# A change to a kernel

A Trainium2 kernel in Tile. Each change is traced through the code before it is run; then its result is given, and at the end why.

## The inputs

From the reference program:

~~~python
D_MODEL = 1024
BATCH = 1
SEQ = 256
DEPTH = 1
HEAD_DIM = 64
N_HEADS_A = 8
N_HEADS_B = 8
D_A = N_HEADS_A * HEAD_DIM
D_B = N_HEADS_B * HEAD_DIM
N_IDX_HEADS = 8
IDX_DIM = 64
D_RNN = 512
N_RNN_BLOCKS = 8
RNN_BLOCK = D_RNN // N_RNN_BLOCKS
CONV_WIDTH = 4
LRU_C = 8.0
D_FF = 4 * D_MODEL
MOBA_BLOCK = 256
MOBA_TOPK = 3
DSA_MAX_TOPK = 256
Q_BLOCK = 128
N_BUCKETS = 32
MAX_DISTANCE = 128
N_BRANCHES = 3
N_ATTN_HEADS = N_HEADS_A + N_HEADS_B
EPS = 1e-6
NEG = -1e30
IN_SPLITS = (D_A, D_A, D_A,
             D_B, D_B, D_B,
             N_IDX_HEADS * IDX_DIM,
             IDX_DIM,
             N_IDX_HEADS,
             D_RNN, D_RNN,
             N_BRANCHES * D_MODEL)
D_IN = sum(IN_SPLITS)
IN_OFFSETS = tuple(int(o) for o in np.cumsum(IN_SPLITS)[:-1])
kernel_name = "hybrid_moba_dsa_rglru_block"
_drawn_inputs = setup_inputs
def setup_inputs(seed: int = 0) -> dict:
    key = jax.random.key(seed)
    ks = jax.random.split(key, 20)
    f32 = jnp.float32
    nrm = lambda k, shape, s: jax.random.normal(k, shape, f32) * s
    u = jax.random.uniform(ks[10], (DEPTH, D_RNN), f32, minval=0.9, maxval=0.999)
    a = u ** (1.0 / LRU_C)
    lam = jnp.log(a) - jnp.log1p(-a)
    return {
        "x": nrm(ks[0], (BATCH, SEQ, D_MODEL), 1.0),
        "rel_bias": nrm(ks[1], (N_BUCKETS, N_ATTN_HEADS), 0.5),
        "norm_mix_g": 1.0 + nrm(ks[2], (DEPTH, D_MODEL), 0.05),
        "w_in": nrm(ks[3], (DEPTH, D_MODEL, D_IN), D_MODEL ** -0.5),
        "conv_w": nrm(ks[4], (DEPTH, CONV_WIDTH, D_RNN), CONV_WIDTH ** -0.5),
        "conv_b": nrm(ks[5], (DEPTH, D_RNN), 0.02),
        "w_r": nrm(ks[6], (DEPTH, N_RNN_BLOCKS, RNN_BLOCK, RNN_BLOCK), RNN_BLOCK ** -0.5),
        "b_r": nrm(ks[7], (DEPTH, D_RNN), 0.1),
        "w_i": nrm(ks[8], (DEPTH, N_RNN_BLOCKS, RNN_BLOCK, RNN_BLOCK), RNN_BLOCK ** -0.5),
        "b_i": nrm(ks[9], (DEPTH, D_RNN), 0.1),
        "lru_lambda": lam,
        "w_pa": nrm(ks[11], (DEPTH, D_A, D_MODEL), D_A ** -0.5),
        "w_pb": nrm(ks[12], (DEPTH, D_B, D_MODEL), D_B ** -0.5),
        "w_pc": nrm(ks[13], (DEPTH, D_RNN, D_MODEL), D_RNN ** -0.5),
        "w_o": nrm(ks[14], (DEPTH, D_MODEL, D_MODEL), D_MODEL ** -0.5),
        "norm_mlp_g": 1.0 + nrm(ks[15], (DEPTH, D_MODEL), 0.05),
        "w_up": nrm(ks[16], (DEPTH, D_MODEL, D_FF), D_MODEL ** -0.5),
        "w_down": nrm(ks[17], (DEPTH, D_FF, D_MODEL), D_FF ** -0.5),
        "final_norm_g": 1.0 + nrm(ks[18], (D_MODEL,), 0.05),
    }
def setup_inputs(seed=0):
    import zlib
    import numpy as np
    out = dict(_drawn_inputs(seed))
    spreads = {}
    factors = {'b_r': 8.0, 'b_i': 7.72}
    for name, (base, spread) in spreads.items():
        noise = np.random.default_rng([zlib.crc32(name.encode()), seed]).standard_normal(out[name].shape)
        drawn = base * np.exp(spread * noise) if base else spread * noise
        out[name] = __import__('jax').numpy.asarray(drawn.astype(out[name].dtype))
    for name, factor in factors.items():
        out[name] = (out[name] * factor).astype(out[name].dtype)
    return out
~~~

## The kernel

This version passes the check below.

~~~python
import math
from contextlib import ExitStack
import numpy as np
import concourse.bass as bass
import concourse.tile as tile
from concourse import mybir
from concourse.masks import make_identity
from concourse._compat import with_exitstack
F32 = mybir.dt.float32
F32R = mybir.dt.float32r
AF = mybir.ActivationFunctionType
ALU = mybir.AluOpType
AX = mybir.AxisListType
PSUM = bass.MemoryType.PSUM
DRAM = bass.MemoryType.DRAM
P = 128
S = 256
DM = 1024
NH = 8
NEG = -1e30
GONE = -3e38
EPS = 1e-6
KEEP = 64
IDX_SCALE = float((8 ** -0.5) * (64 ** -0.5))
GELU_C = math.sqrt(2.0 / math.pi)
NB = 383
TOEP_W = 384
COPIES = 32
TOEP_H = COPIES * 386
C_GMIX, C_GMLP, C_CW, C_CB, C_BR, C_BI, C_LAM = 0, 8, 16, 32, 36, 40, 44
C_END = 48
WARM = (5, 0)
AHEAD = 400
EVAC = 3000
RAW_BUFS = 5
HL_BUFS = 6
@with_exitstack
def layer(ctx, tc, x, wts, kiwi, small, wri, rel_bias, onehot, gfin, out):
    nc = tc.nc
    const = ctx.enter_context(tc.tile_pool(name="const", bufs=1))
    wp = ctx.enter_context(tc.tile_pool(name="wp", bufs=2))
    u4 = ctx.enter_context(tc.tile_pool(name="u4", bufs=8))
    wk = ctx.enter_context(tc.tile_pool(name="wk", bufs=2))
    t2 = ctx.enter_context(tc.tile_pool(name="t2", bufs=7))
    t1 = ctx.enter_context(tc.tile_pool(name="t1", bufs=4))
    sm = ctx.enter_context(tc.tile_pool(name="sm", bufs=4))
    pacc = ctx.enter_context(tc.tile_pool(name="pacc", bufs=3, space=PSUM))
    patt = ctx.enter_context(tc.tile_pool(name="patt", bufs=2, space=PSUM))
    dpool = ctx.enter_context(tc.tile_pool(name="dpool", bufs=1, space=DRAM))
    def f(ap):
        return ap.bitcast(F32)
    def acc_tile(name):
        return pacc.tile([P, 512], F32, tag="acc", name=name)
    def att_tile(name, tag):
        return patt.tile([P, 512], F32, tag=tag, name=name, bufs=1 if tag == "y" else 2)
    def big(name, dt=F32):
        return u4.tile([P, 1024], dt, tag="u4", name=name)
    def side(name, dt=F32):
        return u4.tile([P, 1024], dt, tag="side", name=name, bufs=5)
    def tmp(name, n, dt=F32):
        if n <= 256:
            return t1.tile([P, 256], dt, tag="t1", name=name)[:, :n]
        return t2.tile([P, 512], dt, tag="t2", name=name)[:, :n]
    def prob(name, n, dt=F32R):
        k = 1 if n <= 256 else 2
        return (t1, t2)[k - 1].tile([P, 256 * k], dt, tag=f"p{k}", name=name, bufs=2)[:, :n]
    def tmp2(name, n, dt=F32):
        return tmp(name, 2 * n, dt).rearrange("p (j s) -> p j s", j=2)
    sp = const.tile([P, C_END], F32, name="sp")
    nc.scalar.dma_start(sp, small)
    xt = [const.tile([P, DM], F32, name=f"x{t}") for t in range(2)]
    for h in range(2):
        for t in range(2):
            s = slice(h * 512, (h + 1) * 512)
            nc.sync.dma_start(xt[t][:, s], x[t * P:(t + 1) * P, s])
    ident = const.tile([P, P], F32, name="ident")
    make_identity(nc, ident)
    mhalf = const.tile([P, 1], F32, name="mhalf")
    nc.gpsimd.memset(mhalf, -0.5)
    warm = att_tile("warm", "y")
    zero = tmp("zero", P)
    nc.vector.memset(zero, 0.0)
    def warm_up(n, src):
        for _ in range(n):
            nc.tensor.matmul(warm[:, :P], zero, src, start=True, stop=True)
    warm_up(WARM[0], zero)
    def split(hi, lo, raw):
        nc.scalar.activation(hi, raw, AF.Copy)
        nc.vector.tensor_sub(lo, raw, f(hi))
    def load(i, n=1024):
        r = []
        for j in range(2):
            raw = wp.tile([P, 1024], F32, tag="raw", name=f"raw{i}_{j}", bufs=RAW_BUFS)
            for o in range(0, 1024, n):
                nc.sync.dma_start(raw[:, o:o + n], wts[i, :, j * 1024 + o:j * 1024 + o + n])
            r.append((raw, *(wp.tile([P, 1024], F32R, tag=p, name=f"{p}{i}_{j}", bufs=HL_BUFS) for p in ("hi", "lo"))))
        return r
    next_tile = [0]
    loaded = {}
    def weights():
        i = next_tile[0]
        next_tile[0] += 1
        if i not in loaded:
            with tc.high_priority(offset=AHEAD):
                loaded[i] = load(i)
                for raw, hi, lo in loaded[i]:
                    split(hi, lo, raw)
        return [w[1:] for w in loaded.pop(i)]
    def rstd_of(r, v, name):
        y = sm.tile([P, 1], F32, name=f"y_{name}", tag="y")
        nc.gpsimd.tensor_tensor(y, v, mhalf, op=ALU.pow)
        b = sm.tile([P, 1], F32, name=f"b_{name}", tag="b")
        nc.vector.scalar_tensor_tensor(b, y, v, y, op0=ALU.mult, op1=ALU.mult)
        nc.vector.tensor_scalar(b, b, -0.5, 1.5, op0=ALU.mult, op1=ALU.add)
        nc.vector.tensor_mul(r, y, b)
    def ssq_of(a, name, with_dve=True):
        q = sm.tile([P, 2], F32, name=f"q_{name}", tag="q")
        for h in range(2):
            s = slice(h * 512, (h + 1) * 512)
            scr = tmp(f"scr_{name}{h}", 512)
            if h == 0 or not with_dve:
                nc.scalar.activation(scr, a[:, s], AF.Square, accum_out=q[:, h:h + 1])
            else:
                nc.vector.tensor_tensor_reduce(scr, a[:, s], a[:, s], 1.0, 0.0, ALU.mult, ALU.add, q[:, 1:2])
        ssq = sm.tile([P, 1], F32, name=f"ssq_{name}", tag="ssq")
        nc.vector.tensor_add(ssq, q[:, 0:1], q[:, 1:2])
        return ssq
    def to_features(ps, src):
        for c in range(4):
            nc.tensor.transpose(ps[:, c * P:(c + 1) * P], src[:, c * P:(c + 1) * P], ident)
    def features_hi(ps, t, gcol, xh, h, on_dve=False):
        for c in range(4):
            k = 4 * h + c
            g = sp[:, gcol + k:gcol + k + 1]
            if on_dve:
                nc.vector.tensor_scalar_mul(xh[:, k, t * P:(t + 1) * P], ps[:, c * P:(c + 1) * P], g)
            else:
                nc.scalar.activation(xh[:, k, t * P:(t + 1) * P], ps[:, c * P:(c + 1) * P], AF.Copy, scale=g)
    def features_lo(ps, t, gcol, xh, xl, h):
        for c in range(4):
            k = 4 * h + c
            d = slice(t * P, (t + 1) * P)
            nc.vector.scalar_tensor_tensor(xl[:, k, d], ps[:, c * P:(c + 1) * P], sp[:, gcol + k:gcol + k + 1],
                                           f(xh[:, k, d]), op0=ALU.mult, op1=ALU.subtract)
    PASSES = ((0, 0), (0, 1), (1, 0))
    def fmajor(ps, w, xx, nk=8, ks=None):
        part, ks = ks is not None, ks or range(nk)
        pv = ps.rearrange("p (c t) -> p c t", c=2)
        for c in range(2):
            ww = [z.rearrange("p (k c) -> p k c", c=P) for z in w[c]]
            for n, (a, b) in enumerate(PASSES):
                for k in ks:
                    nc.tensor.matmul(pv[:, c, :], ww[a][:, k, :], xx[b][:, k, :],
                                     start=(n == 0 and k == 0 and (c == 0 or not part)),
                                     stop=(n == 2 and k == nk - 1 and (c == 1 or not part)))
    def tmajor(ps, w, xx, t, k0, nk, first, last):
        ww = [z.rearrange("p (k c) -> p k c", k=nk) for z in w]
        d = slice(t * P, (t + 1) * P)
        for n, (a, b) in enumerate(PASSES):
            for k in range(nk):
                nc.tensor.matmul(ps, xx[b][:, k0 + k, d], ww[a][:, k, :], start=(first and n == 0 and k == 0),
                                 stop=(last and n == 2 and k == nk - 1))
    xnh = const.tile([P, 8, S], F32R, name="xnh", tag="xnh")
    xnl = const.tile([P, 8, S], F32R, name="xnl", tag="xnl")
    xn = (xnh, xnl)
    w0 = load(0, 512)
    loaded[1] = load(1)
    kw = big("kw")
    nc.sync.dma_start(kw, kiwi)
    tp = {(t, h): att_tile(f"tp{t}{h}", "lt"[t]) for t in range(2) for h in range(2)}
    for h in range(2):
        for t in range(2):
            src = xt[t][:, h * 512:(h + 1) * 512]
            to_features(tp[t, h], src)
            warm_up(WARM[1], src[:, :P])
    ps_q0 = acc_tile("ps_qi0")
    with tc.manual_schedule(engines={mybir.EngineType.Activation, mybir.EngineType.DVE, mybir.EngineType.Pool}):
        pieces = [[z[:, o:o + 512] for z in w0[j]] for j in range(2) for o in (0, 512)]
        def piece_hi(i):
            nc.scalar.activation(pieces[i][1], pieces[i][0], AF.Copy)
            if i < 2:
                nc.gpsimd.tensor_sub(pieces[i][2], pieces[i][0], f(pieces[i][1]))
        features_hi(tp[0, 0], 0, C_GMIX, xnh, 0)
        features_hi(tp[1, 0], 1, C_GMIX, xnh, 0, on_dve=True)
        features_lo(tp[0, 0], 0, C_GMIX, xnh, xnl, 0)
        features_hi(tp[0, 1], 0, C_GMIX, xnh, 1)
        features_hi(tp[1, 1], 1, C_GMIX, xnh, 1, on_dve=True)
        for i in range(4):
            piece_hi(i)
        features_lo(tp[1, 0], 1, C_GMIX, xnh, xnl, 0)
        features_lo(tp[0, 1], 0, C_GMIX, xnh, xnl, 1)
        features_lo(tp[1, 1], 1, C_GMIX, xnh, xnl, 1)
        for raw, hi, lo in pieces[2:]:
            nc.vector.tensor_sub(lo, raw, f(hi))
        for j, (raw, hi, lo) in enumerate(loaded[1]):
            nc.scalar.activation(hi, raw, AF.Copy)
            (nc.gpsimd, nc.vector)[j].tensor_sub(lo, raw, f(hi))
        ssq1 = [ssq_of(xt[t], f"n1{t}", False) for t in range(2)]
    pv = ps_q0.rearrange("p (c t) -> p c t", c=2)
    for n, (a, b) in enumerate(((0, 0), (1, 0), (0, 1))):
        for c in range(2):
            ww = w0[c][1 + a].rearrange("p (k c) -> p k c", c=P)
            for k in range(8):
                nc.tensor.matmul(pv[:, c, :], ww[:, k, :], xn[b][:, k, :], start=(n == 0 and c == 0 and k == 0),
                                 stop=(n == 2 and c == 1 and k == 7))
    next_tile[0] = 1
    def first_factors():
        ones = tmp("ones", P)
        nc.gpsimd.memset(ones, 1.0)
        rr = const.tile([P, S], F32, name="rr")
        rr8 = const.tile([P, S], F32, name="rr8")
        r1 = []
        ps = acc_tile("ps_rr")
        for t in range(2):
            v = sm.tile([P, 1], F32, name=f"v1{t}", tag="v")
            nc.vector.tensor_scalar(v, ssq1[t], 1.0 / DM, EPS, op0=ALU.mult, op1=ALU.add)
            r = const.tile([P, 1], F32, name=f"r1{t}")
            rstd_of(r, v, f"n1{t}")
            dg = tmp(f"dg{t}", P)
            nc.vector.tensor_scalar_mul(dg, ident, r)
            nc.tensor.matmul(ps[:, t * P:(t + 1) * P], ones, dg, start=True, stop=True)
            r1.append(r)
        nc.scalar.activation(rr, ps[:, :S], AF.Copy)
        nc.scalar.activation(rr8, ps[:, :S], AF.Copy, scale=0.125)
        return r1, rr, rr8
    cmask = const.tile([P, P], F32, name="cmask")
    nc.gpsimd.memset(cmask, 0.0)
    nc.gpsimd.affine_select(out=cmask, in_=cmask, compare_op=ALU.is_ge, fill=NEG,
                            base=0, pattern=[[-1, P]], channel_multiplier=1)
    def times(dst, ps, row):
        with tc.high_priority(offset=EVAC):
            nc.vector.tensor_mul(dst, ps.rearrange("p (c t) -> p c t", c=2), row[:, None, :].to_broadcast([P, 2, S]))
    def project_f(name, row):
        dst = big(name).rearrange("p (c t) -> p c t", c=4)
        for h in range(2):
            ps = acc_tile(f"ps_{name}{h}")
            fmajor(ps, weights(), xn)
            times(dst[:, 2 * h:2 * h + 2, :], ps, row)
        return dst
    qi = big("qi").rearrange("p (c t) -> p c t", c=4)
    for h in range(2):
        ps = ps_q0
        if h == 1:
            ps = acc_tile("ps_qi1")
            fmajor(ps, weights(), xn)
        nc.scalar.activation(qi[:, 2 * h:2 * h + 2, :], ps.rearrange("p (c t) -> p c t", c=2), AF.Copy)
    r1, rr, rr8 = first_factors()
    tab = const.tile([33, 16], F32, name="tab")
    nc.vector.memset(tab, NEG)
    nc.sync.dma_start(tab[:32, :], rel_bias)
    oh = tmp("oh", 384)[:33]
    nc.sync.dma_start(oh, onehot)
    psr = acc_tile("psr")
    nc.tensor.matmul(psr[:16, :384], tab, oh, start=True, stop=True)
    rrow = tmp("rrow", 384)[:16]
    nc.vector.tensor_copy(rrow, psr[:16, :384])
    toep = dpool.tile([16, TOEP_H], F32, name="toep")
    nc.gpsimd.dma_start(
        bass.AP(tensor=toep.tensor, offset=toep.offset, ap=[[TOEP_H, 16], [TOEP_W + 1, COPIES], [1, NB]]),
        rrow[:, None, :NB].to_broadcast([16, COPIES, NB]))
    def load_bias(h0, name):
        b = wk.tile([P, 4, S], F32, name=name, tag="bias")
        for p in range(0, P, COPIES):
            nc.gpsimd.dma_start(b[p:p + COPIES], bass.AP(tensor=toep.tensor, offset=toep.offset + h0 * TOEP_H + 127 - p,
                                                         ap=[[TOEP_W, COPIES], [TOEP_H, 4], [1, S]]))
        return b
    kwh, kwl = (z.rearrange("p (k c) -> p k c", c=P) for z in (big("kwh", F32R), big("kwl", F32R)))
    split(kwh, kwl, kw.rearrange("p (k c) -> p k c", c=P))
    ps = acc_tile("ps_kw")
    for n, (a, b) in enumerate(PASSES):
        for k in range(8):
            nc.tensor.matmul(ps[:, :S], (kwh, kwl)[a][:, k, :], xn[b][:, k, :], start=(n == 0 and k == 0),
                             stop=(n == 2 and k == 7))
    ki2 = const.tile([P, S], F32, name="ki2")
    wif = tmp("wif", S)
    for o in (0, 64):
        nc.vector.tensor_mul(ki2[o:o + 64], ps[:64, :S], rr[:64])
    nc.vector.tensor_copy(wif[64:], ps[64:, :S])
    wi = const.tile([P, 2, 8], F32, name="wi")
    pt = att_tile("pt_wi", "y")
    for t in range(2):
        nc.tensor.transpose(pt[:, t * 64:(t + 1) * 64], wif[64:, t * P:(t + 1) * P], ident[64:, 64:])
    for t in range(2):
        nc.vector.tensor_scalar(wi[:, t, :], pt[:, t * 64:t * 64 + 8], r1[t], r1[t], op0=ALU.mult, op1=ALU.mult)
    def pair_logits(q, k, c, name):
        ls = []
        for j in range(2):
            r = slice(64 * j, 64 * j + 64)
            kk = k[r] if len(k.shape) == 2 else k[r, c, :]
            l = att_tile(f"l{j}_{name}", "l")
            nc.tensor.matmul(l[:, :S], q[r, c, P:], kk, start=True, stop=True)
            nc.tensor.matmul(l[:, S:S + P], q[r, c, :P], kk[:, :P], start=True, stop=True)
            ls.append(l)
        return [(l[:, S:S + P], l[:, :S], l[:, :S + P]) for l in ls]
    sc = [const.tile([P, P], F32, name="sc0"), const.tile([P, S], F32, name="sc1")]
    for c in range(4):
        ls = pair_logits(qi, ki2, c, f"i{c}")
        for j in range(2):
            h = 2 * c + j
            rl = tmp(f"rl{h}", 512)
            nc.scalar.activation(rl[:, :S + P], ls[j][2], AF.Relu)
            for t, r in enumerate((rl[:, S:S + P], rl[:, :S])):
                w = wi[:, t, h:h + 1]
                if h == 0:
                    nc.vector.tensor_scalar_mul(sc[t], r, w)
                else:
                    nc.vector.scalar_tensor_tensor(sc[t], r, w, sc[t], op0=ALU.mult, op1=ALU.add)
    kmask = []
    for t in range(2):
        n = P * (t + 1)
        if t == 1:
            nc.vector.tensor_scalar_mul(sc[t][:, :P], sc[t][:, :P], IDX_SCALE)
        nc.vector.scalar_tensor_tensor(sc[t][:, n - P:], sc[t][:, n - P:], IDX_SCALE, cmask, op0=ALU.mult, op1=ALU.add)
        cur = sc[t]
        for i in range(KEEP // 8):
            m8 = sm.tile([P, 8], F32, name=f"m8_{t}{i}", tag="m8")
            nc.vector.max(m8, cur)
            nxt = tmp(f"mr{t}{i}", n)
            nc.vector.match_replace(nxt, m8, cur, GONE)
            cur = nxt
        km = const.tile([P, n], F32, name=f"km{t}")
        nc.vector.tensor_scalar(km, cur, -2e38, NEG, op0=ALU.is_gt, op1=ALU.mult)
        kmask.append(km)
    lam = sp[:, C_LAM:C_LAM + 4]
    def tiny(name):
        return sm.tile([P, 4], F32, name=name, tag=name, bufs=1)
    sab, se, s2, ss, sq_, sp8, sp4 = (tiny(n) for n in ("sab", "se", "s2", "ss", "sq_", "sp8", "sp4"))
    nc.scalar.activation(sab, lam, AF.Abs)
    nc.scalar.activation(se, sab, AF.Exp, scale=-1.0)
    nc.gpsimd.tensor_scalar_add(s2, se, 2.0)
    nc.vector.reciprocal(s2, s2)
    nc.gpsimd.tensor_mul(ss, se, s2)
    nc.gpsimd.tensor_mul(sq_, ss, ss)
    nc.gpsimd.memset(sp8, 2.0 / 17.0)
    for d in (15, 13, 11, 9, 7, 5, 3, 1):
        nc.gpsimd.tensor_mul(sp8, sp8, sq_)
        nc.gpsimd.tensor_scalar_add(sp8, sp8, 2.0 / d)
    nc.gpsimd.tensor_mul(sp8, sp8, ss)
    nc.gpsimd.tensor_scalar(s2, lam, -1.0, 0.0, op0=ALU.mult, op1=ALU.max)
    nc.gpsimd.tensor_add(sp8, sp8, s2)
    nc.gpsimd.tensor_scalar_mul(sp4, sp8, 4.0)
    nc.gpsimd.tensor_scalar_mul(sp8, sp8, -4.0)
    hb = sm.tile([P, 8], F32, name="hb", tag="hb", bufs=1)
    nc.gpsimd.tensor_scalar_mul(hb, sp[:, C_BR:C_BR + 8], 0.5)
    wrt = big("wrt").rearrange("p (c d) -> p c d", c=8)
    nc.sync.dma_start(wrt, wri)
    xp = wk.tile([P, 4, S + 3], F32, name="xp", bufs=1)
    nc.gpsimd.memset(xp[:, :, :3], 0.0)
    for h in range(2):
        ps = acc_tile(f"ps_xc{h}")
        fmajor(ps, weights(), xn)
        times(xp[:, 2 * h:2 * h + 2, 3:], ps, rr)
    xc = side("xc").rearrange("p (c t) -> p c t", c=4)
    for c in range(4):
        w = [sp[:, C_CW + 4 * c + i:C_CW + 4 * c + i + 1] for i in range(4)]
        nc.scalar.activation(xc[:, c, :], xp[:, c, 0:S], AF.Identity, scale=w[0],
                             bias=sp[:, C_CB + c:C_CB + c + 1])
        for i in range(1, 4):
            nc.vector.scalar_tensor_tensor(xc[:, c, :], xp[:, c, i:i + S], w[i], xc[:, c, :],
                                           op0=ALU.mult, op1=ALU.add)
    rt, it, av, tv = (side(n).rearrange("p (c t) -> p c t", c=4) for n in ("rt", "it", "av", "tv"))
    for c in range(4):
        ps = att_tile(f"ps_ri{c}", "t")
        nc.tensor.matmul(ps[:, :S], wrt[:, c, :], xc[:, c, :], start=True, stop=True)
        nc.tensor.matmul(ps[:, S:], wrt[:, 4 + c, :], xc[:, c, :], start=True, stop=True)
        nc.scalar.activation(rt[:, c, :], ps[:, :S], AF.Tanh, scale=0.5, bias=hb[:, c:c + 1])
        nc.scalar.activation(it[:, c, :], ps[:, S:], AF.Tanh, scale=0.5, bias=hb[:, 4 + c:5 + c])
        nc.scalar.activation(av[:, c, :], rt[:, c, :], AF.Exp, scale=sp8[:, c:c + 1], bias=sp8[:, c:c + 1])
        nc.scalar.activation(tv[:, c, :], rt[:, c, :], AF.Tanh, scale=sp4[:, c:c + 1], bias=sp4[:, c:c + 1])
    nc.scalar.activation(rt, av, AF.Square)
    nc.vector.scalar_tensor_tensor(it, it, 1.0, xc, op0=ALU.add, op1=ALU.mult)
    nc.vector.scalar_tensor_tensor(tv, rt, 1.0, tv, op0=ALU.add, op1=ALU.mult)
    nc.scalar.activation(tv, tv, AF.Sqrt, scale=0.25)
    nc.vector.tensor_mul(it, it, tv)
    hs = xc
    for c in range(4):
        nc.vector.tensor_tensor_scan(hs[:, c, :], av[:, c, :], it[:, c, :], 0.0, op0=ALU.mult, op1=ALU.add)
    yc = [side("ych", F32R).rearrange("p (c t) -> p c t", c=4), side("ycl", F32R).rearrange("p (c t) -> p c t", c=4)]
    for h in range(2):
        ps = acc_tile(f"ps_yc{h}")
        fmajor(ps, weights(), xn)
        y1 = tmp(f"y1{h}", 512)
        y2 = tmp(f"y2{h}", 512)
        times(y1.rearrange("p (c t) -> p c t", c=2), ps, rr)
        nc.scalar.activation(y2, y1, AF.Square)
        nc.vector.tensor_scalar(y2, y2, 0.044715, 1.0, op0=ALU.mult, op1=ALU.add)
        nc.vector.tensor_mul(y2, y2, y1)
        nc.scalar.activation(y2, y2, AF.Tanh, scale=GELU_C)
        nc.vector.scalar_tensor_tensor(y2, y2, 1.0, y1, op0=ALU.add, op1=ALU.mult)
        hv = hs[:, 2 * h:2 * h + 2, :].rearrange("p c t -> p (c t)")
        nc.vector.scalar_tensor_tensor(y2, y2, 0.5, hv, op0=ALU.mult, op1=ALU.mult)
        ch = yc[0][:, 2 * h:2 * h + 2, :].rearrange("p c t -> p (c t)")
        cl = yc[1][:, 2 * h:2 * h + 2, :].rearrange("p c t -> p (c t)")
        nc.scalar.activation(ch, y2, AF.Copy)
        nc.vector.tensor_sub(cl, y2, f(ch))
    def project_v(name):
        vh, vl = big(name + "h", F32R), big(name + "l", F32R)
        w = [weights(), weights()]
        for t in range(2):
            ps = acc_tile(f"ps_{name}{t}")
            for h in range(2):
                for i in range(2):
                    tmajor(ps, w[h][i], xn, t, 4 * h + 2 * i, 2, h == 0 and i == 0, h == 1 and i == 1)
            s = slice(t * 512, (t + 1) * 512)
            with tc.high_priority(offset=EVAC):
                nc.scalar.activation(vh[:, s], ps, AF.Copy, scale=r1[t])
                nc.vector.scalar_tensor_tensor(vl[:, s], ps, r1[t], f(vh[:, s]), op0=ALU.mult, op1=ALU.subtract)
        return vh, vl
    def attention(q, k, v, h0, masks, name):
        yh, yl = (const.tile([P, 1024], F32R, name=f"y{p}{name}") for p in "hl")
        bias = None
        nxt = pair_logits(q, k, 0, f"{name}0")
        for c in range(4):
            if c % 2 == 0:
                bias = load_bias(h0 + 2 * c, f"bias{name}{c}")
            ls = nxt
            pr = []
            for t in range(2):
                n = P * (t + 1)
                bt = bias[:, 2 * (c % 2):2 * (c % 2) + 2, S - n:]
                if masks is not None:
                    b2 = tmp2(f"b2{name}{c}{t}", n)
                    nc.vector.tensor_add(b2, bt, masks[t][:, None, :].to_broadcast([P, 2, n]))
                    bt = b2
                z = tmp2(f"z{name}{c}{t}", n)
                mx = sm.tile([P, 2], F32, name=f"mx{name}{c}{t}", tag="mx")
                for j in range(2):
                    nc.vector.tensor_tensor_reduce(z[:, j, :], ls[j][t], bt[:, j, :], 1.0, -3.4e38,
                                                   ALU.add, ALU.max, mx[:, j:j + 1])
                nm = sm.tile([P, 2], F32, name=f"nm{name}{c}{t}", tag="nm")
                nc.vector.tensor_scalar_mul(nm, mx, -1.0)
                e = tmp2(f"e{name}{c}{t}", n)
                su = sm.tile([P, 2], F32, name=f"su{name}{c}{t}", tag="su")
                for j in range(2):
                    nc.scalar.activation(e[:, j, :], z[:, j, :], AF.Exp, bias=nm[:, j:j + 1],
                                         accum_out=su[:, j:j + 1])
                rs = sm.tile([P, 2], F32, name=f"rs{name}{c}{t}", tag="rs")
                nc.vector.reciprocal(rs, su)
                for j in range(2):
                    nc.vector.tensor_scalar_mul(e[:, j, :], e[:, j, :], rs[:, j:j + 1])
                pr.append(e)
            if c < 3:
                nxt = pair_logits(q, k, c + 1, f"{name}{c + 1}")
            t0 = att_tile(f"t0{name}{c}", "t")
            t0v = t0.rearrange("p (j t) -> p j t", j=2)
            t1 = att_tile(f"t1{name}{c}", "t")
            for j in range(2):
                nc.tensor.transpose(t0v[:, j, :P], pr[0][:, j, :], ident)
                nc.tensor.transpose(t0v[:, j, P:], pr[1][:, j, :P], ident)
                nc.tensor.transpose(t1[:, j * P:(j + 1) * P], pr[1][:, j, P:], ident)
            p0h = prob(f"p0h{name}{c}", 512)
            p0l = prob(f"p0l{name}{c}", 512)
            p1h = prob(f"p1h{name}{c}", 256)
            p1l = prob(f"p1l{name}{c}", 256)
            nc.scalar.activation(p0h, t0, AF.Copy)
            nc.vector.tensor_sub(p0l, t0, f(p0h))
            nc.scalar.activation(p1h, t1[:, :256], AF.Copy)
            nc.vector.tensor_sub(p1l, t1[:, :256], f(p1h))
            y = att_tile(f"y{name}{c}", "y")
            yv = y.rearrange("p (j t) -> p j t", j=2)
            vs = [[z[:, s * 512 + c * P:s * 512 + (c + 1) * P] for z in v] for s in range(2)]
            nc.tensor.matmul(y, vs[0][0], p0h, start=True, stop=False)
            nc.tensor.matmul(y, vs[0][0], p0l, start=False, stop=False)
            nc.tensor.matmul(y, vs[0][1], p0h, start=False, stop=False)
            for n, (a, b) in enumerate(((0, p1h), (0, p1l), (1, p1h))):
                nc.tensor.matmul(yv[:, :, P:], vs[1][a], b.rearrange("p (j t) -> p j t", j=2),
                                 start=False, stop=(n == 2))
            for j in range(2):
                r = slice(64 * j, 64 * j + 64)
                d = slice(c * S, (c + 1) * S)
                nc.scalar.activation(yh[r, d], yv[r, j, :], AF.Copy)
                nc.vector.tensor_sub(yl[r, d], yv[r, j, :], f(yh[r, d]))
        return [z.rearrange("p (c t) -> p c t", c=4) for z in (yh, yl)]
    vb = project_v("vb")
    kb = project_f("kb", rr)
    qb = project_f("qb", rr8)
    yb = attention(qb, kb, vb, NH, kmask, "b")
    va = project_v("va")
    ka = project_f("ka", rr)
    qa = project_f("qa", rr8)
    ya = attention(qa, ka, va, 0, None, "a")
    mg = [[], []]
    half = []
    for d2 in range(2):
        gt = [side(f"gt{b}{d2}") for b in range(3)]
        for d in range(2 * d2, 2 * d2 + 2):
            for b in range(3):
                ps = acc_tile(f"ps_g{b}{d}")
                fmajor(ps, weights(), xn)
                g = gt[b][:, (d % 2) * 512:(d % 2 + 1) * 512]
                times(g.rearrange("p (c t) -> p c t", c=2), ps, rr)
                nc.scalar.activation(g, g, AF.Tanh, scale=0.5)
        for p in range(2):
            mg[p].append(big(f"m{'hl'[p]}{d2}", F32R))
        for d in range(2 * d2, 2 * d2 + 2):
            mm = tmp(f"mm{d}", 512)
            dd = slice((d % 2) * 512, (d % 2 + 1) * 512)
            for n, (b, yv) in enumerate(((1, yb), (2, yc), (0, ya))):
                if not half:
                    half = weights()
                hi, lo = half.pop(0)
                ps = acc_tile(f"ps_p{b}{d}")
                fmajor(ps, [(hi[:, c * 512:(c + 1) * 512], lo[:, c * 512:(c + 1) * 512]) for c in range(2)], yv, nk=4)
                g = gt[b][:, dd]
                if n == 0:
                    nc.vector.scalar_tensor_tensor(mm, g, 1.0, ps, op0=ALU.add, op1=ALU.mult)
                else:
                    m2 = tmp(f"m2{b}{d}", 512)
                    nc.vector.scalar_tensor_tensor(m2, g, 1.0, ps, op0=ALU.add, op1=ALU.mult)
                    nc.vector.tensor_add(mm, mm, m2)
            dh, dl = (mg[p][d2][:, dd] for p in range(2))
            nc.scalar.activation(dh, mm, AF.Copy, scale=0.5)
            nc.vector.scalar_tensor_tensor(dl, mm, 0.5, f(dh), op0=ALU.mult, op1=ALU.subtract)
    x2h = const.tile([P, 8, S], F32R, name="x2h", tag="xnh")
    x2l = const.tile([P, 8, S], F32R, name="x2l", tag="xnl")
    po = {(t, h): att_tile(f"po{t}{h}", "lt"[h]) for t in range(2) for h in range(2)}
    mv = [[mg[p][kk].rearrange("p (c t) -> p c t", c=4) for p in range(2)] for kk in range(2)]
    def output(t, h, kk, w):
        for i in range(2):
            tmajor(po[t, h], w[2 * kk + i], mv[kk], t, 2 * i, 2, kk == 0 and i == 0, kk == 1 and i == 1)
    def residual(t, h):
        s = slice(h * 512, (h + 1) * 512)
        with tc.high_priority(offset=EVAC):
            nc.vector.tensor_add(xt[t][:, s], xt[t][:, s], po[t, h])
        ps = acc_tile(f"tp2{t}{h}")
        to_features(ps, xt[t][:, s])
        with tc.high_priority(offset=EVAC):
            features_hi(ps, t, C_GMLP, x2h, h)
            features_lo(ps, t, C_GMLP, x2h, x2l, h)
    w = weights() + weights()
    for kk in range(2):
        for t in range(2):
            output(t, 0, kk, w)
    w = weights() + weights()
    for t in range(2):
        residual(t, 0)
        for kk in range(2):
            output(t, 1, kk, w)
    residual(0, 1)
    first = [(acc_tile(f"ps_up{g}"), weights()) for g in range(2)]
    for ps, w in first:
        fmajor(ps, w, (x2h, x2l), ks=range(4))
    residual(1, 1)
    for ps, w in first:
        fmajor(ps, w, (x2h, x2l), ks=range(4, 8))
    gf = big("gf")
    nc.sync.dma_start(gf, gfin.to_broadcast([P, DM]))
    pd = {(t, h): att_tile(f"pd{t}{h}", "lt"[h]) for t in range(2) for h in range(2)}
    NG, LAG = 16, 2
    def squares(g, ps):
        r = prob(f"r{g}", 512, F32)
        nc.scalar.activation(r, ps, AF.Relu)
        hh, hl = tmp(f"hh{g}", 512, F32R), tmp(f"hl{g}", 512, F32R)
        nc.scalar.activation(hh, r, AF.Square)
        nc.vector.tensor_mul(r, r, r)
        nc.vector.tensor_sub(hl, r, f(hh))
        return [z.rearrange("p (c t) -> p c t", c=2) for z in (hh, hl)]
    def down(g, t, h):
        s = slice(h * 512, (h + 1) * 512)
        d = slice(t * P, (t + 1) * P)
        for c in range(2):
            for m, (a, b) in enumerate(PASSES):
                nc.tensor.matmul(pd[t, h], hid[g][b][:, c, d], w_down[g][c][a][:, s],
                                 start=(g == 0 and c == 0 and m == 0), stop=(g == NG - 1 and c == 1 and m == 2))
    hid, w_down = {}, {}
    for g in range(NG):
        if g < 2:
            ps = first[g][0]
        else:
            ps = acc_tile(f"ps_up{g}")
            fmajor(ps, weights(), (x2h, x2l))
        hid[g] = squares(g, ps)
        if g >= LAG:
            w_down[g - LAG] = weights()
            for t in range(2):
                for h in range(2):
                    down(g - LAG, t, h)
    for g in range(NG - LAG, NG):
        w_down[g] = weights()
    for t in range(2):
        for h in range(2):
            for g in range(NG - LAG, NG):
                down(g, t, h)
    r2 = []
    for t in range(2):
        v = sm.tile([P, 1], F32, name=f"v2{t}", tag="v")
        nc.vector.tensor_scalar(v, ssq_of(xt[t], f"n2{t}", False), 1.0 / DM, EPS, op0=ALU.mult, op1=ALU.add)
        r = const.tile([P, 1], F32, name=f"r2{t}")
        nc.vector.reciprocal(r, v)
        nc.scalar.activation(v, v, AF.Sqrt)
        r2.append(r)
    for t in range(2):
        xh = [xt[t][:, h * 512:(h + 1) * 512] for h in range(2)]
        gh = [gf[:, h * 512:(h + 1) * 512] for h in range(2)]
        q = sm.tile([P, 3], F32, name=f"qf{t}", tag="qf")
        nc.vector.scalar_tensor_tensor(xh[0], pd[t, 0], r2[t], xh[0], op0=ALU.mult, op1=ALU.add)
        nc.scalar.activation(tmp(f"sf0{t}", 512), xh[0], AF.Square, accum_out=q[:, 0:1])
        b0 = sm.tile([P, 1], F32, name=f"b0{t}", tag="b0")
        nc.vector.tensor_scalar(b0, q[:, 0:1], 1.0 / DM, EPS, op0=ALU.mult, op1=ALU.add)
        xg = tmp(f"xg{t}", 512)
        nc.vector.tensor_mul(xg, xh[0], gh[0])
        nc.vector.scalar_tensor_tensor(xh[1], pd[t, 1], r2[t], xh[1], op0=ALU.mult, op1=ALU.add)
        nc.vector.tensor_tensor_reduce(tmp(f"sf1{t}", 512), xh[1], xh[1], 1.0, 0.0, ALU.mult, ALU.add, q[:, 1:2])
        xg1 = tmp(f"xg1{t}", 512)
        nc.vector.tensor_mul(xg1, xh[1], gh[1])
        sd = sm.tile([P, 1], F32, name=f"sd{t}", tag="sd")
        nc.scalar.activation(sd, q[:, 1:2], AF.Sqrt, scale=1.0 / DM, bias=b0)
        r = sm.tile([P, 1], F32, name=f"rf{t}", tag="rf")
        nc.vector.reciprocal(r, sd)
        o = big(f"o{t}")
        nc.scalar.activation(o[:, :512], xg, AF.Copy, scale=r)
        nc.vector.tensor_scalar_mul(o[:, 512:], xg1, r)
        nc.sync.dma_start(out[t * P:(t + 1) * P, :], o)
def _fm(w):
    k, n = w.shape
    return w.reshape(k // P, P, n).transpose(1, 0, 2).reshape(P, (k // P) * n)
def _fm2(w):
    return np.concatenate([_fm(w[:, :P]), _fm(w[:, P:])], axis=1)
def _weight_tiles(w_in, w_pa, w_pb, w_pc, w_o, w_up, w_down):
    tiles = []
    def fm(w):
        for j in range(w.shape[1] // 256):
            tiles.append(_fm2(w[:, j * 256:(j + 1) * 256]))
    def tm(w):
        for j in range(w.shape[1] // 512):
            for h in range(2):
                tiles.append(_fm(w[h * 512:(h + 1) * 512, j * 512:(j + 1) * 512]))
    def col(o):
        return w_in[:, o:o + 512]
    fm(col(3072))
    fm(col(3656)), fm(col(4168))
    tm(col(2560)), fm(col(2048)), fm(col(1536))
    tm(col(1024)), fm(col(512)), fm(col(0))
    for d2 in range(2):
        for d in range(2 * d2, 2 * d2 + 2):
            for b in range(3):
                fm(w_in[:, 4680 + b * 1024 + d * 256:4680 + b * 1024 + (d + 1) * 256])
        halves = [_fm2(w[:, d * 256:(d + 1) * 256]) for d in (2 * d2, 2 * d2 + 1) for w in (w_pb, w_pc, w_pa)]
        for j in range(0, 6, 2):
            tiles.append(np.concatenate(halves[j:j + 2], axis=1))
    tm(w_o)
    up = [_fm2(w_up[:, g * 256:(g + 1) * 256]) for g in range(16)]
    down = [_fm(w_down[g * 256:(g + 1) * 256, :]) for g in range(16)]
    tiles += up[:2]
    for g in range(2, 16):
        tiles += [up[g], down[g - 2]]
    tiles += down[14:]
    return np.ascontiguousarray(np.stack(tiles))
def _onehot():
    d = 255 - np.arange(384)
    n = np.maximum(d, 0)
    large = 16 + (np.log(np.maximum(n, 1) / 16.0) / math.log(128 / 16) * 16).astype(np.int64)
    bucket = np.where(n < 16, n, np.minimum(large, 31))
    bucket = np.where(d < 0, 32, bucket)
    return (np.arange(33)[:, None] == bucket[None, :]).astype(np.float32)
def _cols(v):
    return v.reshape(-1, P).T
def _blockdiag(w):
    o = np.zeros((P, 4, P), w.dtype)
    for b in range(8):
        r = slice(64 * (b % 2), 64 * (b % 2) + 64)
        o[r, b // 2, r] = w[b]
    return o
def kernel(**inputs):
    import concourse.bacc as bacc
    from concourse.bass_utils import run_bass_kernel_spmd
    i = {k: np.asarray(v) for k, v in inputs.items()}
    cw = i["conv_w"][0]
    small = np.concatenate(
        [_cols(i["norm_mix_g"][0]), _cols(i["norm_mlp_g"][0]),
         cw.reshape(4, 4, P).transpose(2, 1, 0).reshape(P, 16),
         _cols(i["conv_b"][0]), _cols(i["b_r"][0]), _cols(i["b_i"][0]), _cols(i["lru_lambda"][0])], axis=1)
    w_in = i["w_in"][0]
    arrays = {
        "x": i["x"][0],
        "wts": _weight_tiles(w_in, i["w_pa"][0], i["w_pb"][0], i["w_pc"][0], i["w_o"][0],
                             i["w_up"][0], i["w_down"][0]),
        "kiwi": _fm(np.concatenate([w_in[:, 3584:3656], np.zeros((DM, 56), w_in.dtype)], axis=1)),
        "small": small,
        "wri": np.concatenate([_blockdiag(i["w_r"][0]), _blockdiag(i["w_i"][0])], axis=1),
        "rel_bias": i["rel_bias"],
        "onehot": _onehot(),
        "gfin": i["final_norm_g"].reshape(1, DM),
    }
    arrays = {k: np.ascontiguousarray(v) for k, v in arrays.items()}
    nc = bacc.Bacc("TRN2", target_bir_lowering=False, num_devices=1)
    args = [nc.dram_tensor(k, v.shape, mybir.dt.from_np(v.dtype), kind="ExternalInput").ap()
            for k, v in arrays.items()]
    args.append(nc.dram_tensor("out", (S, DM), F32, kind="ExternalOutput").ap())
    with tile.TileContext(nc, schedule_with_timeline_sim=True) as tc:
        layer(tc, *args)
    r = run_bass_kernel_spmd(nc, [arrays], core_ids=[0])
    return r.results[0]["out"].reshape(1, S, DM)
~~~

## The check

Each version is built for the chip and then run in the instruction-level simulator with its race detector on. The run must end, and the outputs must be finite and agree with the reference within bounds. A version can fail by a data race, a semaphore race, a deadlock, NaN or inf, wrong values, a read of memory that it has not written, or a refusal by the build. The simulator fills memory that was never written with NaN and refuses most reads of bytes that still belong to an earlier tile. Tile gives a tile its slot at its first write; tiles of one tag take their slots in the order in which the code first writes them, while other ready work may be reordered; a deadlock over slots is found when the kernel is built.

## Change 1, to the kernel above

~~~diff
--- before.py
+++ after.py
@@ -64,6 +64,8 @@
     def prob(name, n, dt=F32R):
         k = 1 if n <= 256 else 2
         return (t1, t2)[k - 1].tile([P, 256 * k], dt, tag=f"p{k}", name=name, bufs=2)[:, :n]
+    def queries(name):
+        return t1.tile([P, S], F32R, tag="qs", name=name)
     def tmp2(name, n, dt=F32):
         return tmp(name, 2 * n, dt).rearrange("p (j s) -> p j s", j=2)
     sp = const.tile([P, C_END], F32, name="sp")
@@ -77,6 +79,8 @@
     make_identity(nc, ident)
     mhalf = const.tile([P, 1], F32, name="mhalf")
     nc.gpsimd.memset(mhalf, -0.5)
+    zcol = const.tile([P, 1], F32, name="zcol")
+    nc.gpsimd.memset(zcol, 0.0)
     warm = att_tile("warm", "y")
     zero = tmp("zero", P)
     nc.vector.memset(zero, 0.0)
@@ -237,13 +241,13 @@
             fmajor(ps, weights(), xn)
             times(dst[:, 2 * h:2 * h + 2, :], ps, row)
         return dst
-    qi = big("qi").rearrange("p (c t) -> p c t", c=4)
+    qi = [big(f"qi{p}", F32R).rearrange("p (c t) -> p c t", c=4) for p in "hl"]
     for h in range(2):
         ps = ps_q0
         if h == 1:
             ps = acc_tile("ps_qi1")
             fmajor(ps, weights(), xn)
-        nc.scalar.activation(qi[:, 2 * h:2 * h + 2, :], ps.rearrange("p (c t) -> p c t", c=2), AF.Copy)
+        split(qi[0][:, 2 * h:2 * h + 2, :], qi[1][:, 2 * h:2 * h + 2, :], ps.rearrange("p (c t) -> p c t", c=2))
     r1, rr, rr8 = first_factors()
     tab = const.tile([33, 16], F32, name="tab")
     nc.vector.memset(tab, NEG)
@@ -271,7 +275,7 @@
         for k in range(8):
             nc.tensor.matmul(ps[:, :S], (kwh, kwl)[a][:, k, :], xn[b][:, k, :], start=(n == 0 and k == 0),
                              stop=(n == 2 and k == 7))
-    ki2 = const.tile([P, S], F32, name="ki2")
+    ki2 = tmp("ki2", S)
     wif = tmp("wif", S)
     for o in (0, 64):
         nc.vector.tensor_mul(ki2[o:o + 64], ps[:64, :S], rr[:64])
@@ -282,24 +286,38 @@
         nc.tensor.transpose(pt[:, t * 64:(t + 1) * 64], wif[64:, t * P:(t + 1) * P], ident[64:, 64:])
     for t in range(2):
         nc.vector.tensor_scalar(wi[:, t, :], pt[:, t * 64:t * 64 + 8], r1[t], r1[t], op0=ALU.mult, op1=ALU.mult)
-    def pair_logits(q, k, c, name):
-        ls = []
+    keys = const.tile([P, 2, 2, 2, S], F32R, name="keys")
+    for j in range(2):
+        r = slice(64 * j, 64 * j + 64)
+        for i in range(2):
+            nc.gpsimd.tensor_copy(keys[r, i, :, 1 - j, :], zcol[r, None, :].to_broadcast([64, 2, S]))
+    keys = [[keys[:, i, p] for p in range(2)] for i in range(2)]
+    def pair_keys(i, k):
         for j in range(2):
             r = slice(64 * j, 64 * j + 64)
-            kk = k[r] if len(k.shape) == 2 else k[r, c, :]
-            l = att_tile(f"l{j}_{name}", "l")
-            nc.tensor.matmul(l[:, :S], q[r, c, P:], kk, start=True, stop=True)
-            nc.tensor.matmul(l[:, S:S + P], q[r, c, :P], kk[:, :P], start=True, stop=True)
-            ls.append(l)
-        return [(l[:, S:S + P], l[:, :S], l[:, :S + P]) for l in ls]
+            nc.scalar.activation(keys[i][0][r, j, :], k[r], AF.Copy)
+            nc.gpsimd.tensor_sub(keys[i][1][r, j, :], k[r], f(keys[i][0][r, j, :]))
+    def pair_logits(q, i, name):
+        ls = []
+        for t in range(2):
+            n = P * (t + 1)
+            l = att_tile(f"l{t}_{name}", "l")
+            for m, (a, b) in enumerate(PASSES):
+                nc.tensor.matmul(l[:, :2 * n], q[a][:, t * P:(t + 1) * P], keys[i][b][:, :, :n],
+                                 start=(m == 0), stop=(m == 2))
+            ls.append(l[:, :2 * n])
+        return ls
     sc = [const.tile([P, P], F32, name="sc0"), const.tile([P, S], F32, name="sc1")]
+    pair_keys(0, ki2)
     for c in range(4):
-        ls = pair_logits(qi, ki2, c, f"i{c}")
-        for j in range(2):
-            h = 2 * c + j
-            rl = tmp(f"rl{h}", 512)
-            nc.scalar.activation(rl[:, :S + P], ls[j][2], AF.Relu)
-            for t, r in enumerate((rl[:, S:S + P], rl[:, :S])):
+        ls = pair_logits([z[:, c, :] for z in qi], 0, f"i{c}")
+        for t in range(2):
+            n = P * (t + 1)
+            rl = tmp(f"rl{c}{t}", 2 * n)
+            nc.scalar.activation(rl, ls[t], AF.Relu)
+            for j in range(2):
+                h = 2 * c + j
+                r = rl[:, j * n:(j + 1) * n]
                 w = wi[:, t, h:h + 1]
                 if h == 0:
                     nc.vector.tensor_scalar_mul(sc[t], r, w)
@@ -344,7 +362,7 @@
     nc.gpsimd.tensor_scalar_mul(hb, sp[:, C_BR:C_BR + 8], 0.5)
     wrt = big("wrt").rearrange("p (c d) -> p c d", c=8)
     nc.sync.dma_start(wrt, wri)
-    xp = wk.tile([P, 4, S + 3], F32, name="xp", bufs=1)
+    xp = wk.tile([P, 4, S + 3], F32, name="xp", tag="bias")
     nc.gpsimd.memset(xp[:, :, :3], 0.0)
     for h in range(2):
         ps = acc_tile(f"ps_xc{h}")
@@ -406,14 +424,23 @@
                 nc.scalar.activation(vh[:, s], ps, AF.Copy, scale=r1[t])
                 nc.vector.scalar_tensor_tensor(vl[:, s], ps, r1[t], f(vh[:, s]), op0=ALU.mult, op1=ALU.subtract)
         return vh, vl
-    def attention(q, k, v, h0, masks, name):
-        yh, yl = (const.tile([P, 1024], F32R, name=f"y{p}{name}") for p in "hl")
+    def attention(q, k, v, h0, masks, name, pool):
+        yh, yl = (pool.tile([P, 1024], F32R, name=f"y{p}{name}", **({"tag": "u4"} if pool is u4 else {})) for p in "hl")
         bias = None
-        nxt = pair_logits(q, k, 0, f"{name}0")
+        def pair(c):
+            pair_keys(c % 2, k[:, c, :])
+            qs = [queries(f"q{p}{name}{c}") for p in "hl"]
+            nc.scalar.activation(qs[0], q[:, c, :], AF.Copy)
+            nc.gpsimd.tensor_sub(qs[1], q[:, c, :], f(qs[0]))
+            return qs
+        qs = pair(0)
+        nxt = pair_logits(qs, 0, f"{name}0")
         for c in range(4):
             if c % 2 == 0:
                 bias = load_bias(h0 + 2 * c, f"bias{name}{c}")
             ls = nxt
+            if c < 3:
+                qs = pair(c + 1)
             pr = []
             for t in range(2):
                 n = P * (t + 1)
@@ -425,7 +452,7 @@
                 z = tmp2(f"z{name}{c}{t}", n)
                 mx = sm.tile([P, 2], F32, name=f"mx{name}{c}{t}", tag="mx")
                 for j in range(2):
-                    nc.vector.tensor_tensor_reduce(z[:, j, :], ls[j][t], bt[:, j, :], 1.0, -3.4e38,
+                    nc.vector.tensor_tensor_reduce(z[:, j, :], ls[t][:, j * n:(j + 1) * n], bt[:, j, :], 1.0, -3.4e38,
                                                    ALU.add, ALU.max, mx[:, j:j + 1])
                 nm = sm.tile([P, 2], F32, name=f"nm{name}{c}{t}", tag="nm")
                 nc.vector.tensor_scalar_mul(nm, mx, -1.0)
@@ -440,7 +467,7 @@
                     nc.vector.tensor_scalar_mul(e[:, j, :], e[:, j, :], rs[:, j:j + 1])
                 pr.append(e)
             if c < 3:
-                nxt = pair_logits(q, k, c + 1, f"{name}{c + 1}")
+                nxt = pair_logits(qs, (c + 1) % 2, f"{name}{c + 1}")
             t0 = att_tile(f"t0{name}{c}", "t")
             t0v = t0.rearrange("p (j t) -> p j t", j=2)
             t1 = att_tile(f"t1{name}{c}", "t")
@@ -474,11 +501,11 @@
     vb = project_v("vb")
     kb = project_f("kb", rr)
     qb = project_f("qb", rr8)
-    yb = attention(qb, kb, vb, NH, kmask, "b")
+    yb = attention(qb, kb, vb, NH, kmask, "b", const)
     va = project_v("va")
     ka = project_f("ka", rr)
     qa = project_f("qa", rr8)
-    ya = attention(qa, ka, va, 0, None, "a")
+    ya = attention(qa, ka, va, 0, None, "a", u4)
     mg = [[], []]
     half = []
     for d2 in range(2):
~~~

### Trace

1. The diff, hunk by hunk.
 - `queries`: new tag "qs" in pool `t1`, which has 4 buffers, [128,256] F32R.
 - `zcol`: [128,1] constant, set to 0 by Pool.
 - `qi`: one F32 `big` becomes two F32R `big` tiles (tag "u4"), filled by `split`.
 - `ki2`: moves from `const` to tag "t1".
 - `keys`: [128,2,2,2,256] F32R constant, half zeroed, then rebound as a list of views. `pair_keys` is new, `pair_logits` is rewritten, and the indexer loop is reordered.
 - `xp`: moves to `wk` tag "bias", 2 buffers.
 - `attention`: takes `pool`; gains `pair` and `qs`; logits are indexed `ls[t][:, j*n:(j+1)*n]`. `ya` goes to tag "u4", `yb` stays in `const`.

2. Space. Added per partition: `keys` 8·256·4 = 8192, "qs" 4·1024 = 4096, `zcol` one small padded cell, and the "bias" tag growing from 4096 to 4·259·4 = 4144, padded to 4160, in two buffers, 128. Removed: the two `ya` constants 8192, `ki2` 1024, the private `xp` 4160. The sum is 12416 plus a cell, against 13376. The footprint does not grow.

3. `qi` split. `split(qi[0][:, 2h:2h+2, :], ...)` runs ScalarE Copy from PSUM into hi, then `nc.vector.tensor_sub(lo, raw, f(hi))`, which has one PSUM input and one SBUF input. The Trainium skill's PSUM page allows VectorE one tensor input from PSUM, so this is legal. All shapes are [128,2,256]. For h=0, `ps_q0` stays live until both reads finish; Tile orders these.

4. Zeros in `keys`. For j=0, `r` is partitions 0-63 and the target is slot 1; for j=1, partitions 64-127 and slot 0. The output `keys[r, i, :, 1 - j, :]` is [64,2,256], and `zcol[r, None, :]` is [64,1,1] broadcast to it. It is a Pool SBUF-to-SBUF copy, and `zcol` was memset on Pool earlier. All eight (i,p,j) blocks get their off-diagonal half.

5. Is the other half written before a read? `pair_keys(i, k)` writes `[r, j, :]` for both j, hi by ScalarE and lo by Pool from `k[r]` and `f(keys[i][0][r, j, :])`. The callers' `k` is `ki2` (SBUF, both halves written for o in 0, 64) or `kb[:, c, :]` or `ka[:, c, :]` in SBUF, so Pool never meets PSUM. Set 0 is first filled by `pair_keys(0, ki2)` before the indexer; set 1 by `pair(1)`, ahead of `pair_logits(qs, 1, ...)`. Every byte a matmul reads is therefore written, zeros or values, under the same tile.

6. Python names. In `keys = [[keys[:, i, p] ...]]` the right side is evaluated fully before rebinding, and `pair_keys` is called only later, when `keys` is the list. Inside `attention` the name `t1` is local, but `queries` is defined in `layer` and uses the pool. `pool is u4` resolves through the closure. Nothing breaks.

7. Arithmetic of `pair_logits`. lhsT is `q[a][:, t*P:(t+1)*P]`, 128 rows holding two heads. Block j of `keys` has head j's key in its own 64 rows and zeros in the others, so the 128-row contraction gives head j only. For t=0, n=128: output columns 0-255, rhs [128,2,128]. For t=1, n=256: 512 columns, one bank. Could the 2-D output with a 3-D rhs be a trouble? The element counts match (256, 512) and the walk order is j then s, just what the readers `rl[:, j*n:(j+1)*n]` and `ls[t][:, j*n:(j+1)*n]` take. The printed lines do not show the builder's check of ranks; the counts are consistent.

8. PSUM flags. Each `l` tile now has one group: start at m=0, stop at m=2, the same columns in all three passes. The first pass clears and overwrites, the next two add. Tag "l" has 2 buffers; one call takes both, and the next call's tiles wait for the VectorE or ScalarE readers, which stand earlier in the code. In attention, `nxt` is traced after the `tensor_tensor_reduce` lines of both t.

9. Are `keys` overwritten while in use? `pair(c+1)` at trip c writes set (c+1)%2. At c=0 it fills set 1, which is unused. At c=1 it fills set 0, last read by logits 0, traced before. At c=2 it fills set 1, read by logits 1. The second attention's `pair(0)` rewrites set 0 after logits 2 of the first. Each is a write after a traced read in the same tile, which Tile orders.

10. Tag "qs": trip 0 holds q0 and q1, four slots. q2 needs q0 gone; its only late readers are logits 0 on TensorE, which do not wait on q2. No cycle.

11. Tag "t1": before `ki2` come `zero`, `ones`, `dg0`, `dg1`, whose readers are earlier matmuls. `ki2` and `wif` then take slots. `ki2` ends at `pair_keys(0, ki2)`, before the first `rl{c}0` (2n=256, so "t1"). `rl{c}1` is 512 wide, so "t2". The top-k chain keeps at most two alive.

12. Tag "u4", eight slots. `kw`, `qih`, `qil`, `kwh`, `kwl`, `wrt` are six; `vbh`, `vbl` make eight; `kb` and `qb` take slots freed by `kw`, `kwh` and `kwl`, whose readers precede. Then vb(2), kb, qb, va(2), ka, qa are eight, and `ya`'s pair, first written at the end of trip 0 of the second attention, reuses slots from the first attention. Next va, ka, qa, ya and the first `mg` pair are eight; the second pair waits for va, ka or qa, finished before it. `gf` then has room, since `ya` ends at the last gated projection. No holder waits on a later taker.

13. Tag "bias": `xp` takes one of two slots, `biasb0` the other, `biasb2` needs `xp` released, and `xp`'s last readers are the convolution, long before. Closed.

14. Values. The sum order in `sc` stays h = 0..7 per t, with h==0 writing first. Logits now lose the lo·lo term, as the other projections split into hi and lo here do; that could turn a near-tie in the top 64. It is a small chance and not seen in the lines.

15. Weighing. No schedule-certain fault appears. The riskiest new access is the 128-row contraction over `keys`, closed by the `zcol` copies plus both writes of `pair_keys`. Remaining doubt lies in the rank of the matmul operands and in top-k near-ties. The forecast is that the version passes.

Verdict before the run: it passes the check (chance of passing: 82 in 100).

### Result

The version passed the check.

## Why change 1 passed

A near version was refused by the build:

~~~text
AssertionError: memset: ap has dtype dt.float32r, which MEMSET cannot write (the compiler back end fails NEFF generation with NCC_IXCG864, an ISA check); memset a float32 bitcast of the access pattern instead, ap.bitcast(dt.float32), which fills it with the constant's float32 bits (a float32r matmul truncates the low 12 mantissa bits of whatever the tile holds)
  line 712, in kernel: layer(tc, *args)
  line 288, in layer: nc.gpsimd.memset(kk[64 * j:64 * j + 64, 1 - j, :], 0.0)
~~~

From that version to this one:

~~~diff
--- before.py
+++ after.py
@@ -65,4 +65,6 @@
         k = 1 if n <= 256 else 2
         return (t1, t2)[k - 1].tile([P, 256 * k], dt, tag=f"p{k}", name=name, bufs=2)[:, :n]
+    def queries(name):
+        return t1.tile([P, S], F32R, tag="qs", name=name)
     def tmp2(name, n, dt=F32):
         return tmp(name, 2 * n, dt).rearrange("p (j s) -> p j s", j=2)
@@ -78,4 +80,6 @@
     mhalf = const.tile([P, 1], F32, name="mhalf")
     nc.gpsimd.memset(mhalf, -0.5)
+    zcol = const.tile([P, 1], F32, name="zcol")
+    nc.gpsimd.memset(zcol, 0.0)
     warm = att_tile("warm", "y")
     zero = tmp("zero", P)
@@ -283,8 +287,10 @@
     for t in range(2):
         nc.vector.tensor_scalar(wi[:, t, :], pt[:, t * 64:t * 64 + 8], r1[t], r1[t], op0=ALU.mult, op1=ALU.mult)
-    keys = [[const.tile([P, 2, S], F32R, name=f"k{p}d{i}") for p in "hl"] for i in range(2)]
-    for kk in keys[0] + keys[1]:
-        for j in range(2):
-            nc.gpsimd.memset(kk[64 * j:64 * j + 64, 1 - j, :], 0.0)
+    keys = const.tile([P, 2, 2, 2, S], F32R, name="keys")
+    for j in range(2):
+        r = slice(64 * j, 64 * j + 64)
+        for i in range(2):
+            nc.gpsimd.tensor_copy(keys[r, i, :, 1 - j, :], zcol[r, None, :].to_broadcast([64, 2, S]))
+    keys = [[keys[:, i, p] for p in range(2)] for i in range(2)]
     def pair_keys(i, k):
         for j in range(2):
@@ -424,5 +430,5 @@
         def pair(c):
             pair_keys(c % 2, k[:, c, :])
-            qs = [prob(f"q{p}{name}{c}", S) for p in "hl"]
+            qs = [queries(f"q{p}{name}{c}") for p in "hl"]
             nc.scalar.activation(qs[0], q[:, c, :], AF.Copy)
             nc.gpsimd.tensor_sub(qs[1], q[:, c, :], f(qs[0]))
~~~

The easiest place to break is the zero fill of the off-diagonal half of `keys`. The logits contract all 128 rows over two stacked heads, so those blocks must be zero, and the tile is F32R.

In the near version each tile was filled by `nc.gpsimd.memset(kk[64 * j:64 * j + 64, 1 - j, :], 0.0)`. The build refused that line: the pattern has dtype float32r, which MEMSET cannot write. The rule comes from the message, which adds that the compiler back end would fail it with NCC_IXCG864.

For this fill the version memsets only `zcol`, which is F32, and fills the blocks with `nc.gpsimd.tensor_copy(keys[r, i, :, 1 - j, :], zcol[r, None, :].to_broadcast([64, 2, S]))`. The F32R output now belongs to a copy instruction, and the build accepted it. The four copies (two values each of `j` and `i`, each spanning hi and lo) cover all eight off-diagonal blocks. `pair_keys` writes the other eight before any matmul reads them, so no matmul meets unwritten bytes.

What the near version would have done past the refused memset is not run.

On a chip. No chip run of this version is shown, and a pass in the simulator leaves that open.

The trace in hindsight. The forecast was right. Steps 4, 5 and 7 decided it: the zero blocks, the written blocks and the contraction. Step 4 settled coverage and engine but did not test the F32R output dtype, the point on which the near version fell.

Step 9 is false for the second attention in "it fills set 1, which is unused": there set 1 was last read by logits 3 of the first attention. Tile orders that write after the traced read, so the step's conclusion stands.

The sums in step 2 recount correctly: 8192 + 4096 + 128 = 12416 against 8192 + 1024 + 4160 = 13376.

The pass settles two open doubts: the matmul operands of differing rank in step 7 were accepted, and the lost lo·lo term in step 14 stayed within the check's bounds.

To carry over. When a change zero-fills a float32r tile, check which instruction writes it: the message here refuses a memset on float32r, while a copy from a float32 zero column was accepted. Then count that the fill and the value writes together cover every block the matmul reads.
